# A change to a kernel

A Trainium2 kernel in Tile for eight cores. Each change is traced through the code before it is run; then its result is given, and at the end why.

## The inputs

From the reference program:

~~~python
D_MODEL = 2048
BATCH = 1
SEQ = 256
DEPTH = 2
N_MIXERS = 3
D_FF = 4 * D_MODEL
NORM_EPS = 1e-6
ROPE_THETA = 500000.0
ROPE_FRACTION = 4
NEG_INF = -1e30
NSA_HEAD_DIM = 128
NSA_HEADS = D_MODEL // NSA_HEAD_DIM
NSA_KV_GROUPS = 4
NSA_CMP_BLOCK = 32
NSA_CMP_STRIDE = 16
NSA_SEL_BLOCK = 64
NSA_TOP_N = 16
NSA_WINDOW = 512
NSA_WIN_BLOCK = 128
NSA_QUERY_CHUNK = 64
NSA_FORCE_BONUS = 1e4
NSA_IN = (NSA_HEADS + 6 * NSA_KV_GROUPS) * NSA_HEAD_DIM + 3 * NSA_HEADS
GLA_HEADS = 4
GLA_KEY_DIM = D_MODEL // 2 // GLA_HEADS
GLA_VAL_DIM = D_MODEL // GLA_HEADS
GLA_GATE_RANK = 16
GLA_TAU = 16.0
GLA_CHUNK = 64
GLA_IN = GLA_HEADS * (2 * GLA_KEY_DIM + 2 * GLA_VAL_DIM) + GLA_GATE_RANK
SWA_HEAD_DIM = 64
SWA_HEADS = D_MODEL // SWA_HEAD_DIM
SWA_KV_HEADS = 4
SWA_WINDOW = 128
SWA_BLOCK = 128
SWA_IN = (SWA_HEADS + 2 * SWA_KV_HEADS) * SWA_HEAD_DIM
N_A = (DEPTH + N_MIXERS - 1) // N_MIXERS
N_B = (DEPTH + N_MIXERS - 2) // N_MIXERS
N_C = DEPTH // N_MIXERS
def setup_float32(seed: int = 0) -> dict:
    key = jax.random.key(0)
    keys = iter(jax.random.split(key, 32))
    def normal(shape, scale):
        return scale * jax.random.normal(next(keys), shape, jnp.float32)
    def gain(shape):
        return jnp.ones(shape, jnp.float32) + normal(shape, 0.05)
    nd = NSA_HEAD_DIM
    return {
        "x": normal((BATCH, SEQ, D_MODEL), 1.0),
        "norm_mix": gain((DEPTH, D_MODEL)),
        "norm_mlp": gain((DEPTH, D_MODEL)),
        "mlp_w_up": normal((DEPTH, D_MODEL, D_FF), D_MODEL ** -0.5),
        "mlp_w_down": normal((DEPTH, D_FF, D_MODEL), D_FF ** -0.5),
        "nsa_w_in": normal((N_A, D_MODEL, NSA_IN), D_MODEL ** -0.5),
        "nsa_w_out": normal((N_A, NSA_HEADS * nd, D_MODEL), (NSA_HEADS * nd) ** -0.5),
        "nsa_q_norm": gain((N_A, nd)),
        "nsa_k_norm": gain((N_A, 3, nd)),
        "nsa_cmp_pe": normal((N_A, 2, NSA_CMP_BLOCK, nd), 0.1),
        "nsa_cmp_w1": normal((N_A, 2, NSA_CMP_BLOCK * nd, nd), (NSA_CMP_BLOCK * nd) ** -0.5),
        "nsa_cmp_w2": normal((N_A, 2, nd, nd), nd ** -0.5),
        "gla_w_in": normal((N_B, D_MODEL, GLA_IN), D_MODEL ** -0.5),
        "gla_w_gate_up": normal((N_B, GLA_GATE_RANK, GLA_HEADS * GLA_KEY_DIM), GLA_GATE_RANK ** -0.5),
        "gla_b_gate": normal((N_B, GLA_HEADS * GLA_KEY_DIM), 0.01),
        "gla_o_norm": gain((N_B, GLA_VAL_DIM)),
        "gla_w_out": normal((N_B, GLA_HEADS * GLA_VAL_DIM, D_MODEL), (GLA_HEADS * GLA_VAL_DIM) ** -0.5),
        "swa_w_in": normal((N_C, D_MODEL, SWA_IN), D_MODEL ** -0.5),
        "swa_w_out": normal((N_C, SWA_HEADS * SWA_HEAD_DIM, D_MODEL), (SWA_HEADS * SWA_HEAD_DIM) ** -0.5),
        "swa_q_norm": gain((N_C, SWA_HEAD_DIM)),
        "swa_k_norm": gain((N_C, SWA_HEAD_DIM)),
        "swa_sinks": normal((N_C, SWA_HEADS), 0.5),
    }
def setup_float32(seed=0):
    import zlib
    import numpy as np
    out = dict(_drawn_inputs(seed))
    spreads = {}
    factors = {'nsa_q_norm': 5.045, 'nsa_k_norm': 5.561, 'gla_b_gate': 8.0, 'gla_o_norm': 3.089}
    for name, (base, spread) in spreads.items():
        noise = np.random.default_rng([zlib.crc32(name.encode()), seed]).standard_normal(out[name].shape)
        drawn = base * np.exp(spread * noise) if base else spread * noise
        out[name] = __import__('jax').numpy.asarray(drawn.astype(out[name].dtype))
    for name, factor in factors.items():
        out[name] = (out[name] * factor).astype(out[name].dtype)
    return out
def setup_inputs():
    return {k: jnp.asarray(v).astype(jnp.bfloat16) for k, v in setup_float32(0).items()}
~~~

## The kernel

This version passes the check below. Parts that the changes do not touch are left out, as marked.

~~~python
from contextlib import ExitStack
import numpy as np
import ml_dtypes
import concourse.bass as bass
from concourse import mybir
bf = mybir.dt.bfloat16
f16 = mybir.dt.float16
f32 = mybir.dt.float32
i16 = mybir.dt.int16
AF = mybir.ActivationFunctionType
OP = mybir.AluOpType
AX = mybir.AxisListType
G = [list(range(8))]
D = 2048
EPS = 1e-6
RANKS = ("core_a", "core_b", "hbm")
def input_shard_spec():
    return {
        "norm_mlp": (None, RANKS),
        "mlp_w_up": (None, None, RANKS),
        "mlp_w_down": (None, RANKS, None),
        "nsa_w_out": (None, None, RANKS),
# ... lines 23 to 32 left out
    c16 = np.eye(128, dtype=np.float16)
# ... lines 34 to 40 left out
    c32 = np.zeros((32, 512 + 64), np.float32)
# ... lines 42 to 53 left out
def kernel(tc, ins, outs):
    nc = tc.nc
    V, A, PE, SP, PL = nc.vector, nc.scalar, nc.tensor, nc.sync, nc.gpsimd
    c16n, cbn, c32n = _consts()
    with ExitStack() as st:
# ... lines 59 to 62 left out
        OUTER = {"big8", "wch", "xres", "pay", "payx", "gsq", "dg", "bc1", "u", "rl", "ss", "r2", "rsq2", "wo", "prt"}
        def ps(dt=f32, tag="misc"):
            return psp.tile([128, 512 if dt == f32 else 1024], dt, tag=tag, bufs=5 if tag == "acc" else 3, name="ps" + tag)
        def S(shape, dt, tag=None, bufs=None):
            cnt[0] += 1
            kw = {}
            if tag:
                kw["tag"] = tag
            if bufs:
                kw["bufs"] = bufs
            pool = sb if tag in OUTER else cur[0]
            return pool.tile(shape, dt, name=f"s{cnt[0]}", **kw)
        def mm(out, l, r, start, stop, skip=False):
            return PE.matmul(out, l, r, start=start, stop=stop, skip_group_check=skip)
        flip = [0]
        def evac(out, in_):
            flip[0] ^= 1
            if flip[0]:
                V.tensor_copy(out, in_)
            else:
                A.activation(out, in_, AF.Copy)
        def behind(load, trig):
            tc.add_manual_dep(load.ins, trig.ins.name, mybir.DependencyInfo(mybir.DependencyClass.Sync, mybir.DependencyReason.DATA), reason="load turn")
        A.preload_act_table_set("natural_log_exp_and_others")
        pid = SP.partition_id()
        grp = pid // 2
        par = pid % 2
        slot = V.partition_id() // 2 * 2
        slot_a = A.partition_id() // 2 * 2
        xt = S([128, 2, D], bf, "big8", 2)
        CB = S([128, 416], bf)
        C16 = S([128, 128], f16)
        C32 = S([32, 576], f32)
        VG = S([16, 128], bf)
        VR = S([32, 128], bf)
        SP.dma_start(out=xt[:, 0, :], in_=ins["x"][0, 0:128, :])
        A.dma_start(out=CB[:], in_=nc.inline_tensor(cbn, name="cb")[:, :])
        A.dma_start(out=VG[:], in_=ins["norm_mix"][0, :].rearrange("(k p) -> k p", p=128))
        SP.dma_start(out=xt[:, 1, :], in_=ins["x"][0, 128:256, :])
        id16 = C16[:]
        idb, msk, cmk, tri = CB[:, :128], CB[:, 128:256], CB[:, 256:288], CB[:, 288:416]
        cosq, sinq = C32[:, 0:256], C32[:, 256:512]
        cosc, sinc = C32[:, 512:527], C32[:, 528:543]
        rotm = C32[:, 544:576]
        PL.memset(VR[:], 0.0)
        pe_t = S([16, 2, 128], bf)
        PL.dma_start(out=C32[:], in_=nc.inline_tensor(c32n, name="c32")[:, :])
        PL.dma_start(out=VR[22:23, :], in_=ins["nsa_q_norm"][0:1, :])
        PL.dma_start(out=VR[24:25, :], in_=ins["nsa_k_norm"][0, 0:1, :])
        PL.dma_start(out=pe_t[:], in_=ins["nsa_cmp_pe"][0, 0, :, :].rearrange("(h l) d -> l h d", h=2))
        PL.dma_start(out=C16[:], in_=nc.inline_tensor(c16n, name="c16")[:, :])
        PL.dma_start(out=VR[16:20, :], in_=ins["norm_mlp"][:, :].rearrange("l (a p) -> (l a) p", p=128))
        PL.dma_start(out=VR[27:29, :], in_=ins["gla_o_norm"][0, :].rearrange("(a p) -> a p", p=128))
        SP.dma_start(out=VR[23:24, :], in_=ins["nsa_k_norm"][0, bass.ds(par + 1, 1), :])
        SP.dma_start(out=VR[20:22, :], in_=ins["norm_mix"][1, bass.ds(pid * 256, 256)].rearrange("(a p) -> a p", p=128))
        xo = S([128, 2, 256], bf)
        onesb = S([128, 128], bf)
        onesm = S([128, 128], bf)
        ones32 = S([128, 256], f32)
# ... lines 122 to 124 left out
        vg = S([128, 16], f32)
        vf = S([128, 32], f32)
        GBh = [S([128, 8, 256], bf) for _ in range(2)]
        HX = [S([128, 8, 258], bf) for _ in range(2)]
        RS = [S([128, 8, 256], bf) for _ in range(2)]
        CM = S([128, 8, 32], bf)
        ES = [S([128, 8, 2], bf) for _ in range(2)]
# ... lines 132 to 138 left out
        def ld(out, in_, trig=None, depth=3):
            d = SP.dma_start(out=out, in_=in_)
            if len(recent) >= depth:
                behind(d, recent[-depth])
            if trig is not None:
                behind(d, trig)
            recent.append(d)
            return d
        nsa_pool = tc.sbuf_pool(name="nsa", bufs=1)
        cur[0] = nsa_pool.__enter__()
        wn = S([128, 16, 648], bf, "win", 1)
        w_in = ins["nsa_w_in"]
        def wload(dst, off, n):
            return ld(wn[:, :, dst:dst + n], w_in[0, :, bass.ds(off, n)].rearrange("(k p) c -> p k c", p=128))
# ... lines 153 to 156 left out
            ld(w1[i * 64:(i + 1) * 64, :, :], ins["nsa_cmp_w1"][0, 0, i * 2048:(i + 1) * 2048, :].rearrange("(l j e) c -> j l (e c)", j=64, e=2))
        w2 = S([128, 128], bf)
        ld(w2[:], ins["nsa_cmp_w2"][0, 0, :, :])
        wload(512, par * 1024 + grp * 128 + 3584, 128)
        wload(640, pid * 6 + 5120, 6)
        wload(128, pid * 256, 256)
        ld(xo[:], ins["x"][0, :, bass.ds(pid * 256, 256)].rearrange("(t p) c -> p t c", p=128))
        def mk(n):
            return [S([128, 4096], bf, "wch", 9) for _ in range(n)]
        def up_load(ws, l, i, trig=None):
            src = ins["mlp_w_up"][l, :, :].rearrange("(r a p) f -> a p r f", a=2, p=128)[i // 2]
            dst = ws[i][:].rearrange("p (r f) -> p r f", r=4)
            for j in (0, 2):
                ld(dst[:, j:j + 2, :], src[:, 4 * (i % 2) + j:4 * (i % 2) + j + 2, :], trig)
        def dn_load(ws, l, i, trig=None):
            for j in range(2):
                o = i * 256 + j * 128
                ld(ws[i][:, j * 2048:(j + 1) * 2048], ins["mlp_w_down"][l, o:o + 128, :], trig)
# ... lines 175 to 177 left out
                ld(dst[:, j:j + 8, :], s2[:, j:j + 8, :], trig)
        up1, dn1 = mk(4), mk(4)
        wo1 = S([128, 16, 256], bf, "wo", 1)
        with tc.collective(replica_groups=G, shared_outs=[t[:] for t in GBh + HX + RS + ES + [CM]], sems=24) as cc:
            semi = [0]
            def xchg(dst, src, kind="repeat"):
                s = cc.sems[semi[0]]
# ... lines 185 to 190 left out
            def rsqrt(out, in_, scale, n, bias=eps1):
                t = S([128, n], f32, f"rsq{n}", 2)
                A.activation(t[:], in_, AF.Ln, bias=bias, scale=scale)
                A.activation(out, t[:], AF.Exp, scale=-0.5)
            pvg = ps(bf)
            PE.transpose(pvg[:, :16], VG[:, :], idb[:16, :16])
            V.tensor_copy(vg[:], pvg[:, :16])
            ssq = S([128, 2, 2], f32)
            rs0 = S([128, 2], f32)
            h0 = S([128, 16, 256], f16, "big8", 2)
            dgx = S([128, 2, 128], f16)
            for t in range(2):
                junk = S([128, 2, 1024], bf, "prt", 2)
                A.activation(junk[:, 0, :], xt[:, t, :1024], AF.Square, accum_out=ssq[:, t, 0:1])
                V.scalar_tensor_tensor(junk[:, 1, :], xt[:, t, 1024:], 1.0, xt[:, t, 1024:], OP.mult, OP.mult, accum_out=ssq[:, t, 1:2])
                V.tensor_scalar(ssq[:, t, 1:2], ssq[:, t, 1:2], 1.0 / D, EPS, OP.mult, OP.add)
                rsqrt(rs0[:, t:t + 1], ssq[:, t, 0:1], 1.0 / D, 1, bias=ssq[:, t, 1:2])
                V.tensor_scalar(dgx[:, t, :], idb, rs0[:, t:t + 1], None, OP.mult)
                for kq in range(4):
                    p = ps(f32, "acc")
                    for i in range(4):
                        k = kq * 4 + i
                        mm(p[:, i * 128:(i + 1) * 128], xt[:, t, k * 128:(k + 1) * 128], dgx[:, t, :], True, True)
                    if kq == 1 or (kq == 3 and t == 0):
                        for i in range(4):
                            k = kq * 4 + i
                            A.activation(h0[:, k, t * 128:(t + 1) * 128], p[:, i * 128:(i + 1) * 128], AF.Copy, scale=vg[:, k:k + 1])
                    else:
                        k = kq * 4
                        V.tensor_tensor(h0[:, k:k + 4, t * 128:(t + 1) * 128], p[:].rearrange("p (i f) -> p i f", i=4), vg[:, k:k + 4].unsqueeze(2).to_broadcast([128, 4, 128]), OP.mult)
            pvr = ps(bf)
            PE.transpose(pvr[:, :32], VR[:, :], idb[:32, :32])
            V.tensor_copy(vf[:], pvr[:, :32])
# ... lines 224 to 234 left out
            def proj(p, i, w, c, hk, n=128):
                for k in range(16):
                    mm(p[:n, i * 256:(i + 1) * 256], w[:, k, c:c + n], hk(k), k == 0, k == 15)
            hk0 = lambda k: h0[:, k, :]
            def normrope(p, gain, out, n=256, cs=cosq, sn=sinq, m=1):
                w = m * n
                raw = S([128, 512], f32, "nr_raw", 1)
                V.tensor_scalar(raw[:, :w], p, gain, None, OP.mult)
                sq = S([128, 512], bf, "nr_sq", 1)
                A.activation(sq[:, :w], p, AF.Square)
                rot = ps()
                mm(rot[:32, :w], rotm, raw[:32, :w], True, True)
                ms = ps()
                mm(ms[:, :w], onesm[:], sq[:, :w], True, True)
                r = S([128, 512], f32, "nr_r", 1)
                A.activation(r[:, :w], ms[:, :w], AF.Ln, bias=eps1)
                A.activation(r[:, :w], r[:, :w], AF.Exp, scale=-0.5)
                t1 = S([32, 512], f32, "nr_t1", 1)
                v3 = lambda ap: ap.rearrange("p (m n) -> p m n", m=m)
                bc = lambda ap: ap.unsqueeze(1).to_broadcast([32, m, n])
                V.tensor_tensor(v3(raw[:32, :w]), v3(raw[:32, :w]), bc(cs), OP.mult)
                V.tensor_tensor(v3(t1[:, :w]), v3(rot[:32, :w]), bc(sn), OP.mult)
                V.tensor_tensor(raw[:32, :w], raw[:32, :w], t1[:, :w], OP.add)
                V.tensor_tensor(out[:, :w], raw[:, :w], r[:, :w], OP.mult)
            kown = S([128, 256], f16)
            pk = ps(f32, "acc")
            proj(pk, 0, wn, 0, hk0)
            normrope(pk[:, :256], vf[:, 23:24], kown)
            KV0, KV1 = RS[0], RS[1]
            xchg(KV0[:], kown[:])
            cAB = S([128, 2, 240], bf)
            pc = ps(f32, "acc")
# ... lines 267 to 269 left out
            pc = ps(f32, "acc")
# ... lines 271 to 296 left out
            V.memset(cmp_[:], 0.0)
            V.tensor_copy(cmp_[:, :15], pkc[:, :15])
            xchg(CM[:], cmp_[:].bitcast(bf))
            vown = S([128, 2, 128], bf)
            zg = S([128, 2, 2, 3], f32)
            for t in range(2):
                p = ps(f32, "acc")
# ... lines 304 to 306 left out
                A.activation(zg[:, t].rearrange("p h j -> p (h j)"), p[:, 128:134], AF.Exp, scale=-1.0)
            xchg(KV1[:], vown[:].rearrange("p t d -> p (t d)"))
            V.tensor_scalar(zg[:], zg[:], 1.0, None, OP.add)
            qT = S([128, 512], f16)
            pq = ps(f32, "acc")
            proj(pq, 0, wn, 128, hk0)
            proj(pq, 1, wn, 256, hk0)
            normrope(pq[:, :], vf[:, 22:23], qT, m=2)
            w2d(wo1, ins["nsa_w_out"][0, :, :])
            for i in range(4):
                up_load(up1, 0, i)
            for i in range(4):
                dn_load(dn1, 0, i)
            kT = S([128, 2, 256], f16)
            V.tensor_copy(kT[:], KV0[:].bitcast(f16)[:, bass.ds(slot, 2), :])
            cl = S([128, 2, 16], f32)
            V.tensor_copy(cl[:], CM[:].bitcast(f32)[:, bass.ds(slot, 2), :])
            kcT = S([128, 16], f16)
            normrope(cl[:, 0, :15], vf[:, 24:25], kcT, n=15, cs=cosc, sn=sinc)
            pvc = ps()
            PE.transpose(pvc[:15, :128], cl[:, 1, :15], id32)
            vc = S([16, 128], bf)
            V.tensor_copy(vc[:15, :], pvc[:15, :128])
            vw_ = S([128, 2, 2, 128], bf)
            A.activation(vw_[:].rearrange("p a t d -> p a (t d)"), KV1[:, bass.ds(slot_a, 2), :], AF.Copy)
            xres = [S([128, 256], f32, "xres", 4) for _ in range(2)]
            pxo = ps(bf)
            for t in range(2):
                for a in range(2):
                    PE.transpose(pxo[:, t * 256 + a * 128:t * 256 + (a + 1) * 128], xo[:, t, a * 128:(a + 1) * 128], idb)
            for t in range(2):
                V.tensor_copy(xres[t][:], pxo[:, t * 256:(t + 1) * 256])
            qs_ = lambda h, t: qT[:, h * 256 + t * 128:h * 256 + (t + 1) * 128]
            rsc = S([128, 2, 2], f32)
            P2c = S([128, 2, 2, 16], f16)
# ... lines 342 to 346 left out
                    mm(pcs[:, o:o + 15], idb, cmk[:, t * 16:t * 16 + 15], False, True)
            ngc = S([128, 4], f32)
            V.tensor_reduce(ngc[:], pcs[:, :64].rearrange("p (b c) -> p b c", c=16)[:, :, :15], AX.X, OP.max, negate=True)
            for h in range(2):
                for t in range(2):
                    o = (h * 2 + t) * 16
                    A.activation(P2c[:, h, t, :15], pcs[:, o:o + 15], AF.Exp, bias=ngc[:, h * 2 + t:h * 2 + t + 1], accum_out=rsc[:, t, h:h + 1])
            fc = S([128, 2, 2], f32)
            V.tensor_tensor(fc[:], rsc[:], zg[:, :, :, 0], OP.mult)
            V.reciprocal(fc[:], fc[:])
            V.tensor_scalar(fc[:, 0, :], fc[:, 0, :], hasc, None, OP.mult)
            pct = ps(f16)
            V.tensor_tensor(P2c[:, :, :, :15], P2c[:, :, :, :15], fc[:].rearrange("p t h -> p h t").unsqueeze(3).to_broadcast([128, 2, 2, 15]), OP.mult)
            for h in range(2):
                for t in range(2):
                    PE.transpose(pct[:15, (h * 2 + t) * 128:(h * 2 + t + 1) * 128], P2c[:, h, t, :15], id16)
            pcT = S([16, 512], f16)
            V.tensor_copy(pcT[:15, :], pct[:15, :512])
            def att0():
                p = ps(f32, "acc")
                for h in range(2):
# ... lines 368 to 373 left out
                P = S([128, 4, 128], f16)
                rsw = S([128, 2, 2], f32)
                for b in range(4):
                    A.activation(P[:, b, :], p[:, b * 128:(b + 1) * 128], AF.Exp, bias=ng[:, b:b + 1], accum_out=rsw[:, b // 2, b % 2:b % 2 + 1])
                fac = S([128, 2, 2], f32)
                V.tensor_tensor(fac[:], rsw[:], zg[:, 0, :, 1:3], OP.mult)
                V.reciprocal(fac[:], fac[:])
                V.tensor_tensor(P[:], P[:], fac[:].rearrange("p h a -> p (h a)").unsqueeze(2).to_broadcast([128, 4, 128]), OP.mult)
                pt = ps(f16, "acc")
                for b in range(4):
                    PE.transpose(pt[:, b * 128:(b + 1) * 128], P[:, b, :], id16)
                PT = S([128, 512], f16)
                V.tensor_copy(PT[:, :256], pt[:, :256])
                A.activation(PT[:, 256:], pt[:, 256:512], AF.Copy)
                po = ps()
                for h in range(2):
                    o = po[:, h * 128:(h + 1) * 128]
                    mm(o, vc[:15, :], pcT[:15, h * 256:h * 256 + 128], True, False)
                    for a in range(2):
                        mm(o, vw_[:, a, 0, :], PT[:, (h * 2 + a) * 128:(h * 2 + a + 1) * 128], False, a == 1)
                pay = S([128, 256], bf, "pay", 2)
                V.tensor_copy(pay[:], po[:, :256])
                return xchg(GBh[0][:], pay[:])
            def att1():
                ng = S([128, 2, 2], f32)
                P = S([128, 4, 256], f16)
                rsw = S([128, 2, 2], f32)
                for h in range(2):
                    p = ps(f32, "acc")
# ... lines 403 to 405 left out
                    V.tensor_reduce(ng[:, h, :], p[:].rearrange("p (a k) -> p a k", a=2), AX.X, OP.max, negate=True)
                    for a in range(2):
                        A.activation(P[:, h * 2 + a, :], p[:, a * 256:(a + 1) * 256], AF.Exp, bias=ng[:, h, a:a + 1], accum_out=rsw[:, h, a:a + 1])
                fac = S([128, 2, 2], f32)
                V.tensor_tensor(fac[:], rsw[:], zg[:, 1, :, 1:3], OP.mult)
                V.reciprocal(fac[:], fac[:])
                PT = S([128, 2, 512], f16)
                pt = ps(f16, "acc")
                po = ps()
                for h in range(2):
                    V.tensor_tensor(P[:, 2 * h:2 * h + 2, :], P[:, 2 * h:2 * h + 2, :], fac[:, h, :].unsqueeze(2).to_broadcast([128, 2, 256]), OP.mult)
                    for b in range(4):
                        PE.transpose(pt[:, h * 512 + b * 128:h * 512 + (b + 1) * 128], P[:, 2 * h + b // 2, (b % 2) * 128:(b % 2 + 1) * 128], id16)
                    V.tensor_copy(PT[:, h, :256], pt[:, h * 512:h * 512 + 256])
# ... lines 420 to 423 left out
                        mm(o, vw_[:, b // 2, b % 2, :], PT[:, h, b * 128:(b + 1) * 128], False, b == 3)
                pay = S([128, 256], bf, "pay", 2)
                V.tensor_copy(pay[:], po[:, :256])
                return xchg(GBh[1][:], pay[:])
            att0()
            att1()
            nsa_pool.__exit__(None, None, None)
            gla_pool = tc.sbuf_pool(name="gla", bufs=1, reuse_waits="tile")
            cur[0] = gla_pool.__enter__()
# ... lines 433 to 444 left out
                pp = ps(f32, "acc")
# ... lines 446 to 465 left out
                pp = [ps(f32, "acc") for _ in range(2)]
# ... lines 467 to 483 left out
                    p = ps(f32, "acc")
# ... lines 485 to 493 left out
                    p = ps(f32, "acc")
                    for k in range(8):
                        c = (k % 2) * 2048 + b * 512
                        mm(p[:], u[:, k, :], ws[k // 2][:, c:c + 512], k == 0, k == 7)
                    evac(part[:, 2 * b:2 * b + 2, :].rearrange("p a t -> p (a t)"), p[:])
                return xchg(RS[t][:], part[:], "rearrange")
            def total(t):
                p = ps()
                for r in range(8):
                    mm(p[:, :256], idb, RS[t][:, r, :], r == 0, r == 7)
# ... lines 504 to 507 left out
                V.tensor_tensor(v2(xn_[:]), v2(p[:, :256]), r2b[:].unsqueeze(1).to_broadcast([128, 2, 128]), OP.mult)
                V.tensor_tensor(xn_[:], xn_[:], xold[:], OP.add)
                return xn_
            man = st.enter_context(tc.manual_schedule(engines={mybir.EngineType.PE}))
            x1, x2, x3 = [None, None], [None, None], [None, None]
            x1[0], _ = outproj(0, wo1, GBh, xres[0], 16)
            g = up(up1, 0)
# ... lines 515 to 527 left out
            KD = [S([128, 2, 16, 32], bf) for _ in range(2)]
# ... lines 529 to 553 left out
            CL = 40.0 * 16.0
# ... lines 555 to 561 left out
            def gla(t):
                T = lambda tag, n=256: S([128, n], f32, f"g{tag}", 1)
# ... lines 564 to 566 left out
                bank1, bank2 = ps(f32, "acc"), ps(f32, "acc")
# ... lines 568 to 582 left out
                fm(t, bank1[:, 256:512], wgq, (0, 128))
                kq = T("kq", 512)
                V.tensor_tensor(kq[:].rearrange("p (b t) -> p b t", b=4), bank1[:].rearrange("p (b t) -> p b t", b=4), rgb[:].unsqueeze(1).to_broadcast([128, 4, 128]), OP.mult)
                c3 = cum[:].rearrange("p (b i) -> p b i", i=32)
                c4 = cum[:].rearrange("p (a b i) -> p a b i", a=2, i=32)
                b3 = lambda x_: x_[:].rearrange("p (b i) -> p b i", i=32)
                d2 = T("d2")
                V.tensor_tensor(b3(d2), c3, c3[:, :, 31:32].to_broadcast([128, 8, 32]), OP.subtract)
                A.activation(d2[:], d2[:], AF.Exp, scale=-1.0 / 16)
                d1 = T("d1")
                V.tensor_tensor(b3(d1), c3, c3[:, :, 15:16].to_broadcast([128, 8, 32]), OP.subtract)
# ... lines 594 to 604 left out
                F = S([128, 2, 4, nj], f32)
# ... lines 606 to 616 left out
                if t:
                    KA = S([128, 2, 16, 32], bf)
# ... lines 619 to 625 left out
                pr = ps(f32, "acc")
# ... lines 627 to 658 left out
                ess = S([128, 1], f32)
                V.tensor_copy(ess[:], pss[:, :1])
                xchg(ES[t][:], ess[:].bitcast(bf))
                pay = S([128, 256], bf, "pay", 2)
                V.tensor_tensor(pay[:], po[:, :256], gs[:], OP.mult)
                xchg(GBh[t][:], pay[:])
                yield
            def o_norm(t):
                sh = S([128, 4], f32)
                sg = ES[t][:].bitcast(f32).rearrange("p (h e) t -> p h (e t)", e=2)
                V.tensor_tensor(sh[:], sg[:, :, 0], sg[:, :, 1], OP.add)
                rh = S([128, 4], f32)
                rsqrt(rh[:], sh[:], 1.0 / 512, 4)
                dg = S([128, 4, 128], f32)
                V.tensor_tensor(dg[:], id32.unsqueeze(1).to_broadcast([128, 4, 128]), rh[:].unsqueeze(2).to_broadcast([128, 4, 128]), OP.mult)
                p = ps()
                mm(p[:], ones32[:, :128], dg[:].rearrange("p h t -> p (h t)"), True, True)
                rb = S([128, 4, 128], f32, "rb", 1)
                A.activation(rb[:].rearrange("p h t -> p (h t)"), p[:], AF.Copy)
                for hd in range(4):
                    gv = GBh[t][:, 2 * hd:2 * hd + 2, :].rearrange("p r (a t) -> p (r a) t", a=2)
                    (PL if hd == 3 else V).tensor_tensor(gv, gv, rb[:, hd, :].unsqueeze(1).to_broadcast([128, 4, 128]), OP.mult)
            etot = S([128, 2], f32)
            ga, gb = gla(0), gla(1)
            next(ga)
            next(ga)
            x2[1] = rs_sum(1, r2b1, x1[1])
            _, tx = x2[1], gather_h(x2[1], 20, 1)
            for i in range(1, 4):
                up_load(up2, 1, i, tx if i == 1 else None)
            for i in range(4):
                dn_load(dn2, 1, i)
            next(ga)
            next(ga)
            next(gb)
            next(ga)
            next(ga)
            next(gb)
            next(gb)
            next(gb)
            def x3t(x):
                p = ps()
                for a in range(2):
                    PE.transpose(p[:, a * 128:(a + 1) * 128], x[:, a * 128:(a + 1) * 128], id32)
                xt_ = S([128, 256], f32, "x3t", 2)
                V.tensor_copy(xt_[:], p[:, :256])
                return xt_
            def final(t, r2, x3T):
                p = total(t)
                pay = S([128, 256], bf, "pay", 2)
                V.scalar_tensor_tensor(pay[:], p[:, :256], r2[:, 0:1], x3T[:], OP.mult, OP.add)
                xchg(GBh[t][:], pay[:])
                SP.dma_start(out=outs[0][0, t * 128:(t + 1) * 128, :].rearrange("p (r f) -> p r f", r=8), in_=GBh[t][:])
            o_norm(0)
            x3[0], _ = outproj(0, wo2, GBh, x2[0], 18)
            next(gb)
            next(gb)
            g = up(up2, 0)
            next(g)
            o_norm(1)
            x3[1], _ = outproj(1, wo2, GBh, x2[1], 18)
            u0 = next(g)
            r20 = next(g)
# ... lines 722 to 725 left out
            u1 = next(g)
            r21 = next(g)
            xT1 = x3t(x3[1])
            final(0, r20, xT0)
            down_tok(dn2, u1, 1)
            final(1, r21, xT1)
            gla_pool.__exit__(None, None, None)
~~~

## The check

Each version is built for the chip and then run in the instruction-level simulator with its race detector on. The run must end, and the outputs must be finite and agree with the reference within bounds. A version can fail by a data race, a semaphore race, a deadlock, NaN or inf, wrong values, a read of memory that it has not written, or a refusal by the build. The simulator fills memory that was never written with NaN and refuses most reads of bytes that still belong to an earlier tile. Tile gives a tile its slot at its first write; tiles of one tag take their slots in the order in which the code first writes them, while other ready work may be reordered; a deadlock over slots is found when the kernel is built. The race detector takes semaphore waits and drains, with what follows from them, as order. Queue order serves between TensorE's matmuls and transposes, except in the row-tile case below; on another engine it does not order a compute instruction's write after an earlier compute instruction's read, whatever the distance. It also counts as data races, when nothing orders them, two engines on one PSUM bank and 32-partition quadrant, reads included; two matmuls from different row tiles of one tiling mode into one bank and quadrant; and two Pool instructions in which different Q7 cores both read or both write the same 16 partitions, the cores being counted from each operand's start partition. A wait on an engine's compute instruction covers its earlier compute instructions. Most reads of SBUF or PSUM bytes last written under another tensor's name are refused, padding included.

## Change 1, to the kernel above

~~~diff
--- before.py
+++ after.py
@@ -98,21 +98,21 @@
         SP.dma_start(out=xt[:, 0, :], in_=ins["x"][0, 0:128, :])
         A.dma_start(out=CB[:], in_=nc.inline_tensor(cbn, name="cb")[:, :])
         A.dma_start(out=VG[:], in_=ins["norm_mix"][0, :].rearrange("(k p) -> k p", p=128))
+        A.dma_start(out=C32[:], in_=nc.inline_tensor(c32n, name="c32")[:, :])
+        A.dma_start(out=C16[:], in_=nc.inline_tensor(c16n, name="c16")[:, :])
         SP.dma_start(out=xt[:, 1, :], in_=ins["x"][0, 128:256, :])
         id16 = C16[:]
         idb, msk, cmk, tri = CB[:, :128], CB[:, 128:256], CB[:, 256:288], CB[:, 288:416]
         cosq, sinq = C32[:, 0:256], C32[:, 256:512]
         cosc, sinc = C32[:, 512:527], C32[:, 528:543]
         rotm = C32[:, 544:576]
-        PL.memset(VR[:], 0.0)
+        V.memset(VR[:], 0.0)
         pe_t = S([16, 2, 128], bf)
-        PL.dma_start(out=C32[:], in_=nc.inline_tensor(c32n, name="c32")[:, :])
         PL.dma_start(out=VR[22:23, :], in_=ins["nsa_q_norm"][0:1, :])
         PL.dma_start(out=VR[24:25, :], in_=ins["nsa_k_norm"][0, 0:1, :])
-        PL.dma_start(out=pe_t[:], in_=ins["nsa_cmp_pe"][0, 0, :, :].rearrange("(h l) d -> l h d", h=2))
-        PL.dma_start(out=C16[:], in_=nc.inline_tensor(c16n, name="c16")[:, :])
         PL.dma_start(out=VR[16:20, :], in_=ins["norm_mlp"][:, :].rearrange("l (a p) -> (l a) p", p=128))
         PL.dma_start(out=VR[27:29, :], in_=ins["gla_o_norm"][0, :].rearrange("(a p) -> a p", p=128))
+        PL.dma_start(out=pe_t[:], in_=ins["nsa_cmp_pe"][0, 0, :, :].rearrange("(h l) d -> l h d", h=2))
         SP.dma_start(out=VR[23:24, :], in_=ins["nsa_k_norm"][0, bass.ds(par + 1, 1), :])
         SP.dma_start(out=VR[20:22, :], in_=ins["norm_mix"][1, bass.ds(pid * 256, 256)].rearrange("(a p) -> a p", p=128))
         xo = S([128, 2, 256], bf)
@@ -157,9 +157,9 @@
             ld(w1[i * 64:(i + 1) * 64, :, :], ins["nsa_cmp_w1"][0, 0, i * 2048:(i + 1) * 2048, :].rearrange("(l j e) c -> j l (e c)", j=64, e=2))
         w2 = S([128, 128], bf)
         ld(w2[:], ins["nsa_cmp_w2"][0, 0, :, :])
+        wload(128, pid * 256, 256)
         wload(512, par * 1024 + grp * 128 + 3584, 128)
         wload(640, pid * 6 + 5120, 6)
-        wload(128, pid * 256, 256)
         ld(xo[:], ins["x"][0, :, bass.ds(pid * 256, 256)].rearrange("(t p) c -> p t c", p=128))
         def mk(n):
             return [S([128, 4096], bf, "wch", 9) for _ in range(n)]
@@ -178,7 +178,9 @@
                 ld(dst[:, j:j + 8, :], s2[:, j:j + 8, :], trig)
         up1, dn1 = mk(4), mk(4)
         wo1 = S([128, 16, 256], bf, "wo", 1)
-        with tc.collective(replica_groups=G, shared_outs=[t[:] for t in GBh + HX + RS + ES + [CM]], sems=24) as cc:
+        RSl_, GBl_ = [[S([128, 8, 128], bf) for _ in range(2)] for _ in range(2)]
+        RSl, GBl = [t[:] for t in RSl_], [t[:] for t in GBl_]
+        with tc.collective(replica_groups=G, shared_outs=[t[:] for t in GBh + HX + RS + ES + RSl_ + GBl_ + [CM]], sems=32) as cc:
             semi = [0]
             def xchg(dst, src, kind="repeat"):
                 s = cc.sems[semi[0]]
@@ -192,32 +194,47 @@
                 t = S([128, n], f32, f"rsq{n}", 2)
                 A.activation(t[:], in_, AF.Ln, bias=bias, scale=scale)
                 A.activation(out, t[:], AF.Exp, scale=-0.5)
-            pvg = ps(bf)
-            PE.transpose(pvg[:, :16], VG[:, :], idb[:16, :16])
-            V.tensor_copy(vg[:], pvg[:, :16])
+            st.enter_context(tc.manual_schedule(engines={mybir.EngineType.PE, mybir.EngineType.Activation, mybir.EngineType.DVE}))
             ssq = S([128, 2, 2], f32)
             rs0 = S([128, 2], f32)
             h0 = S([128, 16, 256], f16, "big8", 2)
             dgx = S([128, 2, 128], f16)
-            for t in range(2):
+            def x_stat(t):
                 junk = S([128, 2, 1024], bf, "prt", 2)
                 A.activation(junk[:, 0, :], xt[:, t, :1024], AF.Square, accum_out=ssq[:, t, 0:1])
                 V.scalar_tensor_tensor(junk[:, 1, :], xt[:, t, 1024:], 1.0, xt[:, t, 1024:], OP.mult, OP.mult, accum_out=ssq[:, t, 1:2])
                 V.tensor_scalar(ssq[:, t, 1:2], ssq[:, t, 1:2], 1.0 / D, EPS, OP.mult, OP.add)
+            def x_rstd(t):
                 rsqrt(rs0[:, t:t + 1], ssq[:, t, 0:1], 1.0 / D, 1, bias=ssq[:, t, 1:2])
                 V.tensor_scalar(dgx[:, t, :], idb, rs0[:, t:t + 1], None, OP.mult)
-                for kq in range(4):
-                    p = ps(f32, "acc")
-                    for i in range(4):
-                        k = kq * 4 + i
-                        mm(p[:, i * 128:(i + 1) * 128], xt[:, t, k * 128:(k + 1) * 128], dgx[:, t, :], True, True)
-                    if kq == 1 or (kq == 3 and t == 0):
-                        for i in range(4):
-                            k = kq * 4 + i
-                            A.activation(h0[:, k, t * 128:(t + 1) * 128], p[:, i * 128:(i + 1) * 128], AF.Copy, scale=vg[:, k:k + 1])
-                    else:
-                        k = kq * 4
-                        V.tensor_tensor(h0[:, k:k + 4, t * 128:(t + 1) * 128], p[:].rearrange("p (i f) -> p i f", i=4), vg[:, k:k + 4].unsqueeze(2).to_broadcast([128, 4, 128]), OP.mult)
+            def x_mm(t, kq):
+                p = ps(f32, "acc")
+                for i in range(4):
+                    k = kq * 4 + i
+                    mm(p[:, i * 128:(i + 1) * 128], xt[:, t, k * 128:(k + 1) * 128], dgx[:, t, :], True, True)
+                return p
+            def x_out(t, kq, p, act):
+                k0 = kq * 4
+                if act:
+                    for k in range(k0, k0 + 4):
+                        A.activation(h0[:, k, t * 128:(t + 1) * 128], p[:, (k - k0) * 128:(k - k0 + 1) * 128], AF.Copy, scale=vg[:, k:k + 1])
+                else:
+                    V.tensor_tensor(h0[:, k0:k0 + 4, t * 128:(t + 1) * 128], p[:].rearrange("p (i f) -> p i f", i=4), vg[:, k0:k0 + 4].unsqueeze(2).to_broadcast([128, 4, 128]), OP.mult)
+            x_stat(0)
+            x_rstd(0)
+            pvg = ps(bf)
+            PE.transpose(pvg[:, :16], VG[:, :], idb[:16, :16])
+            V.tensor_copy(vg[:], pvg[:, :16])
+            pp = [x_mm(0, kq) for kq in range(4)]
+            x_out(0, 0, pp[0], False)
+            x_stat(1)
+            x_out(0, 1, pp[1], True)
+            x_rstd(1)
+            x_out(0, 3, pp[3], True)
+            x_out(0, 2, pp[2], False)
+            pp = [x_mm(1, kq) for kq in range(4)]
+            for kq in range(4):
+                x_out(1, kq, pp[kq], kq == 1)
             pvr = ps(bf)
             PE.transpose(pvr[:, :32], VR[:, :], idb[:32, :32])
             V.tensor_copy(vf[:], pvr[:, :32])
@@ -238,28 +255,32 @@
             hk0 = lambda k: h0[:, k, :]
             def normrope(p, gain, out, n=256, cs=cosq, sn=sinq, m=1):
                 w = m * n
-                raw = S([128, 512], f32, "nr_raw", 1)
+                v3 = lambda ap: ap.rearrange("p (m n) -> p m n", m=m)
+                bc = lambda ap: ap.unsqueeze(1).to_broadcast([32, m, n])
+                raw = S([128, 512], f32, "nr_raw", 1) if w > 16 else S([128, 16], f32)
                 V.tensor_scalar(raw[:, :w], p, gain, None, OP.mult)
-                sq = S([128, 512], bf, "nr_sq", 1)
+                sq = S([128, 512], bf, "nr_sq", 1) if w > 16 else S([128, 16], bf)
                 A.activation(sq[:, :w], p, AF.Square)
+                t2 = S([32, 512], f32, "nr_t2", 1) if w > 16 else S([32, 16], f32)
+                (PL if w == 512 else V).tensor_tensor(v3(t2[:, :w]), v3(raw[:32, :w]), bc(cs), OP.mult)
+                yield
                 rot = ps()
                 mm(rot[:32, :w], rotm, raw[:32, :w], True, True)
                 ms = ps()
                 mm(ms[:, :w], onesm[:], sq[:, :w], True, True)
-                r = S([128, 512], f32, "nr_r", 1)
+                r = S([128, 512], f32, "nr_r", 1) if w > 16 else S([128, 16], f32)
                 A.activation(r[:, :w], ms[:, :w], AF.Ln, bias=eps1)
                 A.activation(r[:, :w], r[:, :w], AF.Exp, scale=-0.5)
-                t1 = S([32, 512], f32, "nr_t1", 1)
-                v3 = lambda ap: ap.rearrange("p (m n) -> p m n", m=m)
-                bc = lambda ap: ap.unsqueeze(1).to_broadcast([32, m, n])
-                V.tensor_tensor(v3(raw[:32, :w]), v3(raw[:32, :w]), bc(cs), OP.mult)
+                t1 = S([32, 512], f32, "nr_t1", 1) if w > 16 else S([32, 16], f32)
                 V.tensor_tensor(v3(t1[:, :w]), v3(rot[:32, :w]), bc(sn), OP.mult)
-                V.tensor_tensor(raw[:32, :w], raw[:32, :w], t1[:, :w], OP.add)
+                V.tensor_tensor(raw[:32, :w], t2[:, :w], t1[:, :w], OP.add)
                 V.tensor_tensor(out[:, :w], raw[:, :w], r[:, :w], OP.mult)
+                yield
             kown = S([128, 256], f16)
             pk = ps(f32, "acc")
             proj(pk, 0, wn, 0, hk0)
-            normrope(pk[:, :256], vf[:, 23:24], kown)
+            for _ in normrope(pk[:, :256], vf[:, 23:24], kown):
+                pass
             KV0, KV1 = RS[0], RS[1]
             xchg(KV0[:], kown[:])
             cAB = S([128, 2, 240], bf)
@@ -297,6 +318,25 @@
             V.memset(cmp_[:], 0.0)
             V.tensor_copy(cmp_[:, :15], pkc[:, :15])
             xchg(CM[:], cmp_[:].bitcast(bf))
+            kT = S([128, 2, 256], f16)
+            V.tensor_copy(kT[:], KV0[:].bitcast(f16)[:, bass.ds(slot, 2), :])
+            qT = S([128, 512], f16)
+            pq = ps(f32, "acc")
+            proj(pq, 0, wn, 128, hk0)
+            proj(pq, 1, wn, 256, hk0)
+            cl = S([128, 2, 16], f32)
+            V.tensor_copy(cl[:], CM[:].bitcast(f32)[:, bass.ds(slot, 2), :])
+            kcT = S([128, 16], f16)
+            n1 = normrope(cl[:, 0, :15], vf[:, 24:25], kcT, n=15, cs=cosc, sn=sinc)
+            n2 = normrope(pq[:, :], vf[:, 22:23], qT, m=2)
+            next(n1)
+            next(n2)
+            next(n1)
+            next(n2)
+            pvc = ps()
+            PE.transpose(pvc[:15, :128], cl[:, 1, :15], id32)
+            vc = S([16, 128], bf)
+            V.tensor_copy(vc[:15, :], pvc[:15, :128])
             vown = S([128, 2, 128], bf)
             zg = S([128, 2, 2, 3], f32)
             for t in range(2):
@@ -307,35 +347,11 @@
                 A.activation(zg[:, t].rearrange("p h j -> p (h j)"), p[:, 128:134], AF.Exp, scale=-1.0)
             xchg(KV1[:], vown[:].rearrange("p t d -> p (t d)"))
             V.tensor_scalar(zg[:], zg[:], 1.0, None, OP.add)
-            qT = S([128, 512], f16)
-            pq = ps(f32, "acc")
-            proj(pq, 0, wn, 128, hk0)
-            proj(pq, 1, wn, 256, hk0)
-            normrope(pq[:, :], vf[:, 22:23], qT, m=2)
             w2d(wo1, ins["nsa_w_out"][0, :, :])
             for i in range(4):
                 up_load(up1, 0, i)
             for i in range(4):
                 dn_load(dn1, 0, i)
-            kT = S([128, 2, 256], f16)
-            V.tensor_copy(kT[:], KV0[:].bitcast(f16)[:, bass.ds(slot, 2), :])
-            cl = S([128, 2, 16], f32)
-            V.tensor_copy(cl[:], CM[:].bitcast(f32)[:, bass.ds(slot, 2), :])
-            kcT = S([128, 16], f16)
-            normrope(cl[:, 0, :15], vf[:, 24:25], kcT, n=15, cs=cosc, sn=sinc)
-            pvc = ps()
-            PE.transpose(pvc[:15, :128], cl[:, 1, :15], id32)
-            vc = S([16, 128], bf)
-            V.tensor_copy(vc[:15, :], pvc[:15, :128])
-            vw_ = S([128, 2, 2, 128], bf)
-            A.activation(vw_[:].rearrange("p a t d -> p a (t d)"), KV1[:, bass.ds(slot_a, 2), :], AF.Copy)
-            xres = [S([128, 256], f32, "xres", 4) for _ in range(2)]
-            pxo = ps(bf)
-            for t in range(2):
-                for a in range(2):
-                    PE.transpose(pxo[:, t * 256 + a * 128:t * 256 + (a + 1) * 128], xo[:, t, a * 128:(a + 1) * 128], idb)
-            for t in range(2):
-                V.tensor_copy(xres[t][:], pxo[:, t * 256:(t + 1) * 256])
             qs_ = lambda h, t: qT[:, h * 256 + t * 128:h * 256 + (t + 1) * 128]
             rsc = S([128, 2, 2], f32)
             P2c = S([128, 2, 2, 16], f16)
@@ -347,21 +363,23 @@
                     mm(pcs[:, o:o + 15], idb, cmk[:, t * 16:t * 16 + 15], False, True)
             ngc = S([128, 4], f32)
             V.tensor_reduce(ngc[:], pcs[:, :64].rearrange("p (b c) -> p b c", c=16)[:, :, :15], AX.X, OP.max, negate=True)
-            for h in range(2):
-                for t in range(2):
-                    o = (h * 2 + t) * 16
-                    A.activation(P2c[:, h, t, :15], pcs[:, o:o + 15], AF.Exp, bias=ngc[:, h * 2 + t:h * 2 + t + 1], accum_out=rsc[:, t, h:h + 1])
-            fc = S([128, 2, 2], f32)
-            V.tensor_tensor(fc[:], rsc[:], zg[:, :, :, 0], OP.mult)
-            V.reciprocal(fc[:], fc[:])
-            V.tensor_scalar(fc[:, 0, :], fc[:, 0, :], hasc, None, OP.mult)
-            pct = ps(f16)
-            V.tensor_tensor(P2c[:, :, :, :15], P2c[:, :, :, :15], fc[:].rearrange("p t h -> p h t").unsqueeze(3).to_broadcast([128, 2, 2, 15]), OP.mult)
-            for h in range(2):
-                for t in range(2):
-                    PE.transpose(pct[:15, (h * 2 + t) * 128:(h * 2 + t + 1) * 128], P2c[:, h, t, :15], id16)
-            pcT = S([16, 512], f16)
-            V.tensor_copy(pcT[:15, :], pct[:15, :512])
+            sc_ = S([128, 4, 15], f32)
+            V.tensor_tensor(sc_[:], pcs[:, :64].rearrange("p (b c) -> p b c", c=16)[:, :, :15], ngc[:].unsqueeze(2).to_broadcast([128, 4, 15]), OP.add)
+            A.activation(P2c[:].rearrange("p h t c -> p (h t) c")[:, :, :15], sc_[:], AF.Exp)
+            V.tensor_reduce(rsc[:].rearrange("p t h -> p h t"), P2c[:, :, :, :15], AX.X, OP.add)
+            def cmp_rest():
+                fc = S([128, 2, 2], f32)
+                V.tensor_tensor(fc[:], rsc[:], zg[:, :, :, 0], OP.mult)
+                V.reciprocal(fc[:], fc[:])
+                V.tensor_scalar(fc[:, 0, :], fc[:, 0, :], hasc, None, OP.mult)
+                pct = ps(f16)
+                V.tensor_tensor(P2c[:, :, :, :15], P2c[:, :, :, :15], fc[:].rearrange("p t h -> p h t").unsqueeze(3).to_broadcast([128, 2, 2, 15]), OP.mult)
+                for h in range(2):
+                    for t in range(2):
+                        PE.transpose(pct[:15, (h * 2 + t) * 128:(h * 2 + t + 1) * 128], P2c[:, h, t, :15], id16)
+                pcT = S([16, 512], f16)
+                V.tensor_copy(pcT[:15, :], pct[:15, :512])
+                return pcT
             def att0():
                 p = ps(f32, "acc")
                 for h in range(2):
@@ -375,16 +393,19 @@
                 rsw = S([128, 2, 2], f32)
                 for b in range(4):
                     A.activation(P[:, b, :], p[:, b * 128:(b + 1) * 128], AF.Exp, bias=ng[:, b:b + 1], accum_out=rsw[:, b // 2, b % 2:b % 2 + 1])
+                yield
                 fac = S([128, 2, 2], f32)
                 V.tensor_tensor(fac[:], rsw[:], zg[:, 0, :, 1:3], OP.mult)
                 V.reciprocal(fac[:], fac[:])
-                V.tensor_tensor(P[:], P[:], fac[:].rearrange("p h a -> p (h a)").unsqueeze(2).to_broadcast([128, 4, 128]), OP.mult)
+                for b in range(4):
+                    V.tensor_scalar(P[:, b, :], P[:, b, :], fac[:, b // 2, b % 2:b % 2 + 1], None, OP.mult)
                 pt = ps(f16, "acc")
                 for b in range(4):
                     PE.transpose(pt[:, b * 128:(b + 1) * 128], P[:, b, :], id16)
                 PT = S([128, 512], f16)
                 V.tensor_copy(PT[:, :256], pt[:, :256])
                 A.activation(PT[:, 256:], pt[:, 256:512], AF.Copy)
+                yield
                 po = ps()
                 for h in range(2):
                     o = po[:, h * 128:(h + 1) * 128]
@@ -393,7 +414,8 @@
                         mm(o, vw_[:, a, 0, :], PT[:, (h * 2 + a) * 128:(h * 2 + a + 1) * 128], False, a == 1)
                 pay = S([128, 256], bf, "pay", 2)
                 V.tensor_copy(pay[:], po[:, :256])
-                return xchg(GBh[0][:], pay[:])
+                xchg(GBh[0][:], pay[:])
+                yield
             def att1():
                 ng = S([128, 2, 2], f32)
                 P = S([128, 4, 256], f16)
@@ -406,6 +428,7 @@
                     V.tensor_reduce(ng[:, h, :], p[:].rearrange("p (a k) -> p a k", a=2), AX.X, OP.max, negate=True)
                     for a in range(2):
                         A.activation(P[:, h * 2 + a, :], p[:, a * 256:(a + 1) * 256], AF.Exp, bias=ng[:, h, a:a + 1], accum_out=rsw[:, h, a:a + 1])
+                yield
                 fac = S([128, 2, 2], f32)
                 V.tensor_tensor(fac[:], rsw[:], zg[:, 1, :, 1:3], OP.mult)
                 V.reciprocal(fac[:], fac[:])
@@ -413,7 +436,8 @@
                 pt = ps(f16, "acc")
                 po = ps()
                 for h in range(2):
-                    V.tensor_tensor(P[:, 2 * h:2 * h + 2, :], P[:, 2 * h:2 * h + 2, :], fac[:, h, :].unsqueeze(2).to_broadcast([128, 2, 256]), OP.mult)
+                    for a in range(2):
+                        V.tensor_scalar(P[:, 2 * h + a, :], P[:, 2 * h + a, :], fac[:, h, a:a + 1], None, OP.mult)
                     for b in range(4):
                         PE.transpose(pt[:, h * 512 + b * 128:h * 512 + (b + 1) * 128], P[:, 2 * h + b // 2, (b % 2) * 128:(b % 2 + 1) * 128], id16)
                     V.tensor_copy(PT[:, h, :256], pt[:, h * 512:h * 512 + 256])
@@ -424,9 +448,24 @@
                         mm(o, vw_[:, b // 2, b % 2, :], PT[:, h, b * 128:(b + 1) * 128], False, b == 3)
                 pay = S([128, 256], bf, "pay", 2)
                 V.tensor_copy(pay[:], po[:, :256])
-                return xchg(GBh[1][:], pay[:])
-            att0()
-            att1()
+                xchg(GBh[1][:], pay[:])
+                yield
+            a0, a1 = att0(), att1()
+            next(a0)
+            pcT = cmp_rest()
+            next(a0)
+            next(a1)
+            vw_ = S([128, 2, 2, 128], bf)
+            A.activation(vw_[:].rearrange("p a t d -> p a (t d)"), KV1[:, bass.ds(slot_a, 2), :], AF.Copy)
+            next(a0)
+            next(a1)
+            xres = [S([128, 256], f32, "xres", 4) for _ in range(2)]
+            pxo = ps(bf)
+            for t in range(2):
+                for a in range(2):
+                    PE.transpose(pxo[:, t * 256 + a * 128:t * 256 + (a + 1) * 128], xo[:, t, a * 128:(a + 1) * 128], idb)
+            for t in range(2):
+                V.tensor_copy(xres[t][:], pxo[:, t * 256:(t + 1) * 256])
             nsa_pool.__exit__(None, None, None)
             gla_pool = tc.sbuf_pool(name="gla", bufs=1, reuse_waits="tile")
             cur[0] = gla_pool.__enter__()
@@ -497,6 +536,15 @@
                         mm(p[:], u[:, k, :], ws[k // 2][:, c:c + 512], k == 0, k == 7)
                     evac(part[:, 2 * b:2 * b + 2, :].rearrange("p a t -> p (a t)"), p[:])
                 return xchg(RS[t][:], part[:], "rearrange")
+            def down_last(ws, u, fh):
+                part = S([128, 8, 128], bf, "prt", 2)
+                for b in range(2):
+                    p = ps(f32, "acc")
+                    for k in range(8):
+                        c = (k % 2) * 2048 + b * 1024
+                        mm(p[:], u[:, k, :], ws[k // 2][:, c:c + 1024].rearrange("p (r h f) -> p h r f", r=4, h=2)[:, fh], k == 0, k == 7)
+                    evac(part[:, 4 * b:4 * b + 4, :].rearrange("p a t -> p (a t)"), p[:])
+                return xchg(RSl[fh], part[:], "rearrange")
             def total(t):
                 p = ps()
                 for r in range(8):
@@ -508,7 +556,6 @@
                 V.tensor_tensor(v2(xn_[:]), v2(p[:, :256]), r2b[:].unsqueeze(1).to_broadcast([128, 2, 128]), OP.mult)
                 V.tensor_tensor(xn_[:], xn_[:], xold[:], OP.add)
                 return xn_
-            man = st.enter_context(tc.manual_schedule(engines={mybir.EngineType.PE}))
             x1, x2, x3 = [None, None], [None, None], [None, None]
             x1[0], _ = outproj(0, wo1, GBh, xres[0], 16)
             g = up(up1, 0)
@@ -583,11 +630,12 @@
                 fm(t, bank1[:, 256:512], wgq, (0, 128))
                 kq = T("kq", 512)
                 V.tensor_tensor(kq[:].rearrange("p (b t) -> p b t", b=4), bank1[:].rearrange("p (b t) -> p b t", b=4), rgb[:].unsqueeze(1).to_broadcast([128, 4, 128]), OP.mult)
+                yield
                 c3 = cum[:].rearrange("p (b i) -> p b i", i=32)
                 c4 = cum[:].rearrange("p (a b i) -> p a b i", a=2, i=32)
                 b3 = lambda x_: x_[:].rearrange("p (b i) -> p b i", i=32)
                 d2 = T("d2")
-                V.tensor_tensor(b3(d2), c3, c3[:, :, 31:32].to_broadcast([128, 8, 32]), OP.subtract)
+                PL.tensor_tensor(b3(d2), c3, c3[:, :, 31:32].to_broadcast([128, 8, 32]), OP.subtract)
                 A.activation(d2[:], d2[:], AF.Exp, scale=-1.0 / 16)
                 d1 = T("d1")
                 V.tensor_tensor(b3(d1), c3, c3[:, :, 15:16].to_broadcast([128, 8, 32]), OP.subtract)
@@ -659,41 +707,39 @@
                 ess = S([128, 1], f32)
                 V.tensor_copy(ess[:], pss[:, :1])
                 xchg(ES[t][:], ess[:].bitcast(bf))
+                og = T("og")
+                V.tensor_tensor(og[:], po[:, :256], gs[:], OP.mult)
+                yield
+                sh = S([128, 1], f32)
+                sg = S([128, 2], f32)
+                V.tensor_copy(sg[:], ES[t][:].bitcast(f32)[:, bass.ds(slot, 2), 0])
+                V.tensor_tensor(sh[:], sg[:, 0:1], sg[:, 1:2], OP.add)
+                rh = S([128, 1], f32)
+                rsqrt(rh[:], sh[:], 1.0 / 512, 1)
+                rb = bcast(rh[:])
                 pay = S([128, 256], bf, "pay", 2)
-                V.tensor_tensor(pay[:], po[:, :256], gs[:], OP.mult)
+                V.tensor_tensor(v2(pay[:]), v2(og[:]), rb[:].unsqueeze(1).to_broadcast([128, 2, 128]), OP.mult)
                 xchg(GBh[t][:], pay[:])
                 yield
-            def o_norm(t):
-                sh = S([128, 4], f32)
-                sg = ES[t][:].bitcast(f32).rearrange("p (h e) t -> p h (e t)", e=2)
-                V.tensor_tensor(sh[:], sg[:, :, 0], sg[:, :, 1], OP.add)
-                rh = S([128, 4], f32)
-                rsqrt(rh[:], sh[:], 1.0 / 512, 4)
-                dg = S([128, 4, 128], f32)
-                V.tensor_tensor(dg[:], id32.unsqueeze(1).to_broadcast([128, 4, 128]), rh[:].unsqueeze(2).to_broadcast([128, 4, 128]), OP.mult)
-                p = ps()
-                mm(p[:], ones32[:, :128], dg[:].rearrange("p h t -> p (h t)"), True, True)
-                rb = S([128, 4, 128], f32, "rb", 1)
-                A.activation(rb[:].rearrange("p h t -> p (h t)"), p[:], AF.Copy)
-                for hd in range(4):
-                    gv = GBh[t][:, 2 * hd:2 * hd + 2, :].rearrange("p r (a t) -> p (r a) t", a=2)
-                    (PL if hd == 3 else V).tensor_tensor(gv, gv, rb[:, hd, :].unsqueeze(1).to_broadcast([128, 4, 128]), OP.mult)
             etot = S([128, 2], f32)
             ga, gb = gla(0), gla(1)
             next(ga)
             next(ga)
             x2[1] = rs_sum(1, r2b1, x1[1])
-            _, tx = x2[1], gather_h(x2[1], 20, 1)
+            tx = gather_h(x2[1], 20, 1)
             for i in range(1, 4):
                 up_load(up2, 1, i, tx if i == 1 else None)
             for i in range(4):
                 dn_load(dn2, 1, i)
             next(ga)
             next(ga)
+            next(ga)
             next(gb)
             next(ga)
+            next(gb)
             next(ga)
             next(gb)
+            next(ga)
             next(gb)
             next(gb)
             def x3t(x):
@@ -709,13 +755,12 @@
                 V.scalar_tensor_tensor(pay[:], p[:, :256], r2[:, 0:1], x3T[:], OP.mult, OP.add)
                 xchg(GBh[t][:], pay[:])
                 SP.dma_start(out=outs[0][0, t * 128:(t + 1) * 128, :].rearrange("p (r f) -> p r f", r=8), in_=GBh[t][:])
-            o_norm(0)
             x3[0], _ = outproj(0, wo2, GBh, x2[0], 18)
+            next(gb)
             next(gb)
             next(gb)
             g = up(up2, 0)
             next(g)
-            o_norm(1)
             x3[1], _ = outproj(1, wo2, GBh, x2[1], 18)
             u0 = next(g)
             r20 = next(g)
@@ -726,7 +771,15 @@
             u1 = next(g)
             r21 = next(g)
             xT1 = x3t(x3[1])
+            down_last(dn2, u1, 0)
             final(0, r20, xT0)
-            down_tok(dn2, u1, 1)
-            final(1, r21, xT1)
+            down_last(dn2, u1, 1)
+            for fh in range(2):
+                p = ps()
+                for r in range(8):
+                    mm(p[:, :128], idb, RSl[fh][:, r, :], r == 0, r == 7)
+                pay = S([128, 128], bf, "payl", 2)
+                V.scalar_tensor_tensor(pay[:], p[:, :128], r21[:, 0:1], xT1[:, fh * 128:(fh + 1) * 128], OP.mult, OP.add)
+                xchg(GBl[fh], pay[:])
+                SP.dma_start(out=outs[0][0, 128:256, :].rearrange("p (r h f) -> p h r f", r=8, h=2)[:, fh], in_=GBl[fh])
             gla_pool.__exit__(None, None, None)
~~~

### Trace

1. The hunks, in order.
   - Loads: `C32` and `C16` move to the Activation queue, the `VR` memset moves to Vector, and `pe_t` loads last.
   - `wload(128, ...)` moves up.
   - New shared buffers `RSl_` and `GBl_`, four of [128,8,128] bf16; sems go 24 to 32.
   - PE, Activation and DVE are now in manual order from the start. The x norm is split into `x_stat`, `x_rstd`, `x_mm`, `x_out`.
   - `normrope` becomes a generator with `t2`, small tiles for w of 16 or less, and a Pool multiply at w == 512.
   - The q and compressed-key work moves before `vown`.
   - The compressed softmax becomes one exp plus a reduce; `cmp_rest` is a function.
   - `att0` and `att1` become generators; `vw_` and `xres` move later.
   - `down_last` is added.
   - `gla` gains two yields, a Pool subtract and its own o-norm; `o_norm` goes.
   - The tail uses two feature halves.

2. Loads. Does `V.memset(VR[:], 0.0)` still precede the row DMAs? It is written first, and the DMAs overlap its bytes, so Tile orders them across queues. Every row that was loaded is still loaded. `C32` and `C16` are written under their own names before any read.

3. x norm in fixed order: can PSUM slots jam? Tag `acc` has 5 slots. `x_mm(0,0..3)` takes four, `x_mm(1,0)` the fifth, and `x_mm(1,1)` needs one of `pp[0]` to `pp[3]` released. All their readers (`x_out(0,0)`, `(0,1)`, `(0,3)`, `(0,2)`) are written before `x_mm(1,*)`, and the matmuls they wait on are already issued. `vg` is copied before the first `x_out`, and `dgx[:,1,:]` is made in `x_rstd(1)` before its matmuls. No slot waits on later work.

4. Tag `big8`: `xt` and `h0` are 2*2048*2 and 16*256*2 bytes, 8 KiB each, in two slots. `junk` (`prt`, 2 slots) is written at t=0 and t=1. The count holds.

5. `normrope`. For `kown` the loop `for _ in normrope(...)` runs it whole. Then n1 (w=15) and n2 (w=512) interleave. Could n1 hold the single `nr_raw` slot while n2 asks for it? n1 takes the separate [128,16] tiles, so only n2 uses the tags, after `kown` is finished. On misc PSUM (3 slots), n1's `rot` and `ms` are consumed before n2's pair is written in program order. n2's third allocation finds a slot whose readers are already queued.

6. `(PL if w == 512 else V).tensor_tensor(v3(t2...), v3(raw[:32...]), bc(cs))`: all three operands are SBUF and start at partition 0, so Pool touches no PSUM and each Q7 core keeps its own 16 partitions. `raw[:32]` is overwritten by the add only after the `rot` matmul and the Pool multiply have read it; Tile tracks these tiles and inserts those waits. The arithmetic is unchanged, raw*cos + rot*sin.

7. `cl` reads `CM` after `xchg(CM...)`, and `kT` reads `KV0` after its exchange. Does an earlier read block a send that a peer needs? Both sends are written before these reads on every core, so all cores reach them.

8. Compressed softmax. `sc_` is pcs + (-max) in f32 with one PSUM operand, which Vector allows. A wholly masked row gives 0 and exp 1, as with the bias form; `hasc` still multiplies it away. `rsc` viewed as p h t receives the sum over 15 columns, the same index as the old `rsc[:, t, h]`. The sum is now over f16-rounded values, a difference near 1e-3 or less. The output is f32.

9. Attention order: a0 to its first yield, `cmp_rest`, a0, a1, `vw_`, a0, a1. `vw_` is read only in a0's third part and a1's second; `pcT` likewise, so both names are bound. The `zg` + 1 is written before `cmp_rest`. The scalars `fac[:, b // 2, b % 2:b % 2 + 1]` are f32 [128,1] and replace the broadcast value for value. Part of both functions is left out.

10. `gla` yields. Before, ga was advanced 2+2+1+1 = 6 times and gb 1+3+2 = 6. Two yields are added. Now ga has 2+3+1+1+1 = 8, and gb has 5, then 3, = 8. So `GBh[0]` is exchanged before `outproj(0, wo2, ...)` and `GBh[1]` before `outproj(1, ...)`.

11. Could gb's one-buffer `g...` tiles be first written before ga's readers in fixed order, a slot deadlock? Order: ga1-5, gb1, ga6, gb2, ga7, gb3, ga8. `og` is read in ga8, and gb7 writes the next `og` afterwards; that closes. For `kq` and `d2` the other yields and readers are left out, so no cycle can be shown.

12. Source-side o-norm. Old: head h = rank//2 summed slots 2h and 2h+1. New: `slot` = pid//2*2, two slots, `ES` as f32 is [128,8,1]: the same sum for the core's own head. `bcast` is left out; its result is used with the `r2b` shape, [128,128]. `pay` is then multiplied per token column, equal to the old later scaling. `V2` indices agree: [128,2,128].

13. Pool `d2`: is `cum` in PSUM, which the Trainium skill says Pool cannot reach? `cum[:]` splits into 8 blocks of 32, 256 columns, while `ps` tiles have 512 or 1024; so it is an SBUF tile.

14. `down_last`: c = (k%2)*2048 + b*1024; the last trip is 2048+1024, ending at 4096. The view (r=4,h=2,f=128), `[:, fh]`, gives 4*128 = 512 columns, one bank. `part` rows 4b to 4b+3 are ranks. The receiver sums 8 slots of 128, adds `xT1[:, fh*128:...]`, and the output view `p h r f` at fh is [128,8,128], matching `GBl[fh]`. The matmul's operand is 3-D against a flat `p[:]` of equal count, which is legal for the engine.

15. Semaphores: the exchanges grow by two (one `down_last`, one final half), within 32 given that 24 served before. `RSl_` and `GBl_` are fresh and each written by one exchange, so no peer can overwrite unread data. `RS[1]`, now read later by `vw_`, is next sent into only after outputs that depend on that read.

16. Space: shared buffers add 4*2 KiB = 8 KiB, `nr_t2` 2 KiB, `og` 1 KiB, `payl` 0.5 KiB. The gla pool loses two `dg` of 2 KiB and `rb` of 2 KiB. The total cannot be formed from printed lines.

17. Weighing: no printed line fails. What is left is hidden: one-buffer tiles of `gla` under fixed order, and space. The riskiest new access is the Activation read of `KV1` into `vw_` after both score stages, closed by the send of `KV1` written earlier on every core and by the attention outputs depending on it. The forecast is a pass, a slot deadlock at build being the likeliest failure.

Verdict before the run: it passes the check (chance of passing: 77 in 100).

### Result

The version deadlocked.

~~~text
concourse.bass_interp.DeadlockException: Deadlock detected!
Core 0, ins I-671, BassTilePoolBoundary (release boundary of pool nsa) from kernel.py::469 deadlocked waiting for instruction I-2433, InstMatmult from kernel.py::76 to complete in instruction I-671
Core 0, ins I-671, BassTilePoolBoundary (release boundary of pool nsa) from kernel.py::469 deadlocked waiting for instruction I-2434, InstMatmult from kernel.py::76 to complete in instruction I-671
Core 0, ins I-671, BassTilePoolBoundary (release boundary of pool nsa) from kernel.py::469 deadlocked waiting for instruction I-2412, InstRemoteDMABroadcastHostgenTriggerAnt from kernel.py::189 to complete in instruction I-671
Core 0, ins I-671, BassTilePoolBoundary (release boundary of pool nsa) from kernel.py::469 deadlocked waiting for instruction I-2413, InstRemoteWaitInc from kernel.py::191 to complete in instruction I-671
Core 0, ins I-671, BassTilePoolBoundary (release boundary of pool nsa) from kernel.py::469 deadlocked waiting for instruction I-2439, InstRemoteDMABroadcastHostgenTriggerAnt from kernel.py::189 to complete in instruction I-671
Core 0, ins I-671, BassTilePoolBoundary (release boundary of pool nsa) from kernel.py::469 deadlocked waiting for instruction I-2440, InstRemoteWaitInc from kernel.py::191 to complete in instruction I-671
Core 0, ins I-671, BassTilePoolBoundary (rel
~~~

## Trying a fix

The message says that I-671, the release boundary of pool nsa, waits for matmuls I-2433 and I-2434 and for two sends with their counts, I-2412/I-2413 and I-2439/I-2440; it is cut after that. These numbers lie far above the boundary's own, so they are most likely in the tail. The change allocates `RSl_` and `GBl_` by an untagged `S` after `cur[0] = nsa_pool.__enter__()`. `S` takes any tag outside `OUTER` from `cur[0]`, so all four are nsa tiles. Among their users are `down_last`, the last `mm(p[:, :128], idb, RSl[fh][:, r, :], ...)` and `xchg(GBl[fh], pay[:])`, all three written after the pool's exit. The release waits for them, while they follow gla work that waits for the release. The buffers must outlive both inner pools. The place beside `ES`, before nsa opens, gives that as for the other shared buffers. No other printed nsa tile is used after the exit.

~~~diff
--- before.py
+++ after.py
@@ -130,4 +130,5 @@
         CM = S([128, 8, 32], bf)
         ES = [S([128, 8, 2], bf) for _ in range(2)]
+        RSl_, GBl_ = [[S([128, 8, 128], bf) for _ in range(2)] for _ in range(2)]
         V.memset(epsc[:, 0:1], EPS)
         V.memset(epsc[:, 1:2], 1.0)
@@ -179,5 +180,4 @@
         up1, dn1 = mk(4), mk(4)
         wo1 = S([128, 16, 256], bf, "wo", 1)
-        RSl_, GBl_ = [[S([128, 8, 128], bf) for _ in range(2)] for _ in range(2)]
         RSl, GBl = [t[:] for t in RSl_], [t[:] for t in GBl_]
         with tc.collective(replica_groups=G, shared_outs=[t[:] for t in GBh + HX + RS + ES + RSl_ + GBl_ + [CM]], sems=32) as cc:
~~~

The four buffers then belong to the outer pool, and the nsa boundary waits only for work written before it. The nsa phase keeps its total, since 8 KiB only moves outwards. The gla phase gains 8 KiB, against 6 KiB lost with two `dg` and `rb` and about 1.5 KiB gained by `og` and `payl`. Space in gla is the chief risk, then a race or a wrong value in later code that the deadlock hid. A pass is more likely than not. Chance of passing: 76 in 100.

The patched version was refused by the build.

~~~text
ValueError: Not enough space for pool "gla" with 45.84375 kb per partition, max_allocated=0 in MemoryType.SB. There was 45.40625 kb per partition left
Pool allocated at kernel.py:471
~~~

### A second try, on top of the first

The boundary fault is out of the way of the build, but the first patch fell short in space: the 8 KiB of `RSl_` and `GBl_` now also stand during gla. The build counts 45.84375 KiB for pool gla against 45.40625 left, so 0.4375 KiB is missing. The change itself adds more than that to gla: `pay = S([128, 128], bf, "payl", 2)` takes 128 * 2 bytes * 2 slots = 0.5 KiB there, as "payl" is not in `OUTER`. The outer tag "pay" has two slots of 256 bf16 columns, and a tile of 128 columns fits in one. With that tag gla needs 45.34375 KiB, 0.0625 below the limit, and the outer pool does not grow. The repair must keep the slot turns sound: the two tail payloads take the slots of the `gla(1)` and `final(0)` payloads, whose sends are written earlier and wait on nothing later.

~~~diff
--- before.py
+++ after.py
@@ -779,5 +779,5 @@
                 for r in range(8):
                     mm(p[:, :128], idb, RSl[fh][:, r, :], r == 0, r == 7)
-                pay = S([128, 128], bf, "payl", 2)
+                pay = S([128, 128], bf, "pay", 2)
                 V.scalar_tensor_tensor(pay[:], p[:, :128], r21[:, 0:1], xT1[:, fh * 128:(fh + 1) * 128], OP.mult, OP.add)
                 xchg(GBl[fh], pay[:])
~~~

The total closes with 64 bytes per partition to spare, since both slots of "payl" leave gla and "pay" keeps its size. The slot wait falls on sends already in the queue, so it adds no cycle. Each send reads only the 128 columns just written. What remains is a fault in the simulator that the deadlock and the space refusal hid, such as a race in the moved work or in the tail; a pass is still more likely. Chance of passing: 77 in 100.

The patched version passed the check.

The run confirms that tiles made before `nsa` opens end the deadlock, and that tag "pay" frees the room the first patch lacked; the patched version was not run on a chip. It cures the fault and keeps the whole change. It gives up the separate slots of "payl": the tail payloads wait for earlier sends. That these are those of `gla(1)` and `final(0)` assumes no left-out "pay" write in between.

## Why change 1 failed

The rule comes from the code: `pool = sb if tag in OUTER else cur[0]`, so a tile that is untagged, or whose tag is not in `OUTER`, lives only as long as the pool that is current at its line. `up1`, `dn1` and `wo1` stand at the same place and are protected by their tags; `GBh`, `HX`, `RS`, `ES` and `CM` by being made before `nsa` is entered. A tile moved outwards takes its space in the `gla` phase too.

On a chip. The build stops while the instructions are being ordered, so no program exists and nothing reaches a chip.

The trace in hindsight. The forecast was wrong. Step 15 said "`RSl_` and `GBl_` are fresh and each written by one exchange", and step 16 said the "shared buffers add 4*2 KiB". Both treated the tiles as lasting to the end of the kernel without asking which pool `S` draws from. Step 1 listed them only by shape. The exit of `nsa`, long before the calls of `down_last`, is printed.

Step 17 named a slot deadlock at build as the likeliest failure, but placed it in hidden one-buffer tiles of `gla`, which the printed part of the message does not mention. Its "no printed line fails" is false, and so is "What is left is hidden".

Step 16 rightly said that the total cannot be formed from printed lines. Space bore on the repair: with the four tiles in the outer pool the `gla` phase was short, until the change's own "payl" gave way. The counts hold on recounting: eight advances each for `ga` and `gb` in step 10, two more exchanges in step 15. Step 5 has a slip that does not bear on the result: it speaks of "n2's third allocation" in misc PSUM, while `n2` allocates only two such tiles, `rot` and `ms`.

To carry over. When a change adds a tile through a helper that may allocate from a current pool, find which pool the tile comes from at that line and check that the tile's last use comes before that pool's exit.
